# A change to a kernel

A Trainium2 kernel in Tile. Each change is traced through the code before it is run; then its result is given, and at the end why.

## The inputs

From the reference program:

~~~python
D_MODEL = 1024
BATCH = 1
SEQ = 512
DEPTH = 1
CHUNK = 64
D_MIX = 2 * D_MODEL
SSD_WIDTH = D_MIX // 2
SSD_HEAD_DIM = 64
SSD_HEADS = SSD_WIDTH // SSD_HEAD_DIM
SSD_GROUPS = 2
SSD_HPG = SSD_HEADS // SSD_GROUPS
SSD_STATE = 128
SSD_CONV = 4
SSD_CONV_CH = SSD_WIDTH + 2 * SSD_GROUPS * SSD_STATE
SC_WIDTH = D_MIX - SSD_WIDTH
SC_GROUP_DIM = 64
SC_GROUPS = SC_WIDTH // SC_GROUP_DIM
SC_CONV = 3
IN_COLS = SSD_WIDTH + SSD_CONV_CH + SSD_HEADS + 3 * SC_WIDTH
N_EXPERT_GROUPS = 4
EXPERTS_PER_GROUP = 8
N_EXPERTS = N_EXPERT_GROUPS * EXPERTS_PER_GROUP
TOP_K_IN_GROUP = 2
D_FF_EXPERT = D_MODEL // 2
EXPERT_BLOCK = 128
EPS = 1e-6
GRID_W = 64
CTX_LEN = 256
ATT_HEADS = 16
ATT_KV_HEADS = 4
ATT_HEAD_DIM = 64
ATT_GROUP = ATT_HEADS // ATT_KV_HEADS
WINDOW = 128
ATT_BLOCK = 128
ROPE_BASE = 10000.0
ATT_SCALE = ATT_HEAD_DIM ** -0.5
ML_HEADS = 4
ML_QK_DIM = 128
ML_V_DIM = 256
ML_CHUNK = 128
D_FF = 2816
CONV_W = 3
NEG_INF = -1e30
ATT_Q_W = ATT_HEADS * ATT_HEAD_DIM
def setup_inputs(seed=0):
    out = dict(first_inputs(seed))
    for name, value in second_inputs(seed + 1).items():
        if name != "x":
            out[name + "_2"] = value
    return out
def setup_inputs(seed=0):
    import zlib
    import numpy as np
    out = dict(_drawn_inputs(seed))
    spreads = {}
    factors = {'ssd_conv_b': 3.81,
     'ssd_norm': 2.984,
     'final_norm': 2.77,
     'ctx_2': 3.579,
     'b_mod_2': 2.816,
     'norm1_w_2': 8.0,
     'q_norm_w_2': 8.0,
     'k_norm_w_2': 8.0,
     'attn_sink_2': 8.0,
     'ml_norm_w_2': 49.777,
     'norm2_w_2': 8.0,
     'conv_b_2': 8.0}
    for name, (base, spread) in spreads.items():
        noise = np.random.default_rng([zlib.crc32(name.encode()), seed]).standard_normal(out[name].shape)
        drawn = base * np.exp(spread * noise) if base else spread * noise
        out[name] = jnp.asarray(drawn.astype(out[name].dtype))
    for name, factor in factors.items():
        out[name] = (out[name] * factor).astype(out[name].dtype)
    return out
~~~

## The kernel

This version passes the check below. Parts that the changes do not touch are left out, as marked.

~~~python
from collections import deque
from contextlib import ExitStack
from itertools import chain, cycle, islice
import numpy as np
import concourse.bass as bass
import concourse.tile as tile
from concourse import mybir
from concourse.bass import ds
from concourse._compat import with_exitstack
F32 = mybir.dt.float32
F32R = mybir.dt.float32r
BF16 = mybir.dt.bfloat16
# ... lines 13 to 19 left out
P = 128
T = 512
D = 1024
NT = 4
# ... lines 24 to 28 left out
        self.at = {}
        self.n = 0
    def add(self, name, n):
        self.at[name] = (self.n, n)
# ... lines 33 to 96 left out
    def tile(self, shape, dt, tag="", name=None, **kw):
        if tag in self.rows:
            return self.rows[tag][0:shape[0], 0:shape[1]]
        return self.pool.tile(shape, dt, tag=tag, name=name, **kw)
class K:
# ... lines 102 to 141 left out
    def pool(self, name, bufs=1, side="right"):
# ... lines 143 to 148 left out
    def dense(self, parts, mode, evac, cols=512, nt=NT, tick=None, eng=None, halves=False, blocks=None):
# ... lines 150 to 159 left out
        for src, hi, lo, nk in parts:
            for k0 in range(0, nk, kb):
# ... lines 162 to 165 left out
                for k1 in range(0, kn, ks):
                    wh = self.wsp.tile([P, ks, cols], F32R, tag="wh", name="wh")
                    wl = self.wsp.tile([P, ks, cols], F32R, tag="wl", name="wl")
                    self.split(wh, wl, w[:, k1:k1 + ks, :], eng[k // ks % 2] if type(eng) is tuple else eng)
# ... lines 170 to 172 left out
                    if whole and k1 + ks < kn:
                        continue
                    todo = [(i, v, a, b) for a, b in (((0, half), (half, n)) if cut else ((0, n),))
                            for v in ws for i in range(nb)]
                    if whole and not cut:
                        for _ in tick:
                            pass
                        todo.sort(key=lambda o: o[0])
                    for m, (i, (kw, kt, wh, wl), a, b) in enumerate(todo):
                        for kk in range(ks):
                            for j, (x, y) in enumerate(((wh, hi), (wh, lo), (wl, hi))):
                                st = kt + kk == 0 and j == 0 and i % per == 0 and a == 0
                                sp = kt + kk == tot - 1 and j == 2
                                if mode == "T":
                                    x, y = x[:, kk, i * P:(i + 1) * P], y[:, kw + kk, a:b]
                                else:
                                    x, y = y[:, kw + kk, i * P:(i + 1) * P], x[:, kk, a:b]
                                nc.tensor.matmul(ps[i][:, a:b], x, y, start=st, stop=sp,
                                                 skip_group_check=(per > 1 or halves))
                        if whole and not cut and m % len(ws) == len(ws) - 1:
                            evac(i, ps[i])
                            next(blocks)
                    if whole and not cut:
                        return
                    ws = []
                    if tick is not None:
                        next(tick, None)
        for i in range(nb):
            evac(i, ps[i])
    def run(self):
        self.setup()
        self.phase_a()
        self.phase_b()
        self.phase_c()
    def setup(self):
        nc, tc, a, ctx = self.nc, self.tc, self.a, self.ctx
        self.loaded = deque()
        self.const = ctx.enter_context(tc.tile_pool(name="const", bufs=1, side="left"))
        self.ring = ctx.enter_context(tc.tile_pool(name="ring", bufs=3, side="left"))
        self.dram = ctx.enter_context(tc.tile_pool(name="dram", bufs=1, space=DRAM))
        self.mm = self.psum("mm", 4)
        self.aux = self.psum("aux", 4)
        self.mst = self.const.tile([P, 8, 257], F32, name="ml_state")
        self.mcf = self.const.tile([ROWS, 1], F32, name="ml_m")
        self.xpool = self.pool("xp", side="left")
        self.x = self.xpool.tile([P, NT, D], F32, name="x_res")
        self.pv = self.const.tile([P, PV.n], F32, name="pv")
        self.ringa = self.pool("ringa", bufs=2, side="left")
        self.set_rings([(self.ring, 3), (self.ringa, 2)])
        self.wide = self.pool("wide")
        self.cst = self.const.tile([P, CS.n], F32, name="cst")
        cut = CS["ident"].stop
        load = nc.sync.dma_start
        load(self.x[:, 0, :], a["x"][0, 0 * P:1 * P, :])
        load(self.x[:, 1, :], a["x"][0, 1 * P:2 * P, :])
        load(self.cst[:, 0:cut], a["cst"][:, 0:cut])
        load(self.pv, a["pv"])
        w0 = self.load_w(a["w_in"][0][0:512, 2048:2560])
        self.loaded.append(w0)
        load(self.x[:, 2, :], a["x"][0, 2 * P:3 * P, :])
        load(self.x[:, 3, :], a["x"][0, 3 * P:4 * P, :])
        load(self.cst[:, cut:], a["cst"][:, cut:])
        self.ident = self.cst[:, CS["ident"]]
        self.tri = self.cst[:, CS["tri"]]
        self.ones = self.cst[:, CS["ones"]]
        self.rw = self.const.tile([P, RW.n], F32, name="rw")
        self.mhalf = self.const.tile([P, 8], F32, name="mhalf")
        nc.vector.memset(self.mhalf, -0.5)
        self.rsel = self.const.tile([GR, ROWS], F32R, name="rsel")
        nc.vector.tensor_copy(self.rsel, self.cst[0:GR, CS["rsel"]])
        self.mod = self.dram.tile([2, 6 * D], F32, name="mod")
        self.xd = self.dram.tile([T, D], F32, name="x_spill")
        self.ad = self.dram.tile([2, P, 8, T], F32R, name="att_spill")
        self.gd = self.dram.tile([P, 8, T], F32, name="gate_spill")
        self.yd = self.dram.tile([P, 8, T], F32, name="y_spill")
        self.ye = self.dram.tile([YROWS, D], F32, name="y_rows")
        self.hd = self.dram.tile([T, D], F32, name="h_rows")
        self.mod_at = 0
    def mod_steps(self, n):
        for _ in range(n):
# ... lines 253 to 258 stand in the diff
        g, k = divmod(i, KD)
        if i == 0:
            mp = self.const
            cc = self.pv[:, PV["cc"]]
            th = mp.tile([P, 16], F32, name="cth")
            nc.scalar.activation(th, cc, AF.Tanh, scale=0.5)
            sc = mp.tile([P, 16], F32, name="csilu")
            nc.vector.scalar_tensor_tensor(sc, th, 1.0, cc, op0=ALU.add, op1=ALU.mult)
            self.cw = mp.tile([P, KD, 2, 16], F32, name="cw")
            nc.vector.tensor_scalar(self.cw.rearrange("p k r m -> p (k r) m"),
                                    sc[:, :, None].to_broadcast([P, 16, 16]), 0.5, None, op0=ALU.mult)
        if k == 0:
            self.mod_bt = self.bt_pool.tile([P, 512], F32, tag="bt", name="bt")
            for j in range(4):
                o = g * 2048 + j * 512
                nc.scalar.dma_start(self.mod_bt[32 * j:32 * j + 32, :],
                                    bass.AP(tensor=bm.tensor, offset=bm.offset + o, ap=[[0, 32], [1, 512]]))
            if g == 0:
                self.mod_ps = self.aux.tile([P, 512], F32, tag="ax", name="pmod")
        w = self.load_w(wm[P * k:P * k + P, g * 2048:g * 2048 + 2048], 1, 2048)
        if g:
            self.mod_acc(w, g, k)
            return
        ps = self.mod_ps
        for j in range(4):
            nc.tensor.matmul(ps[32 * j:32 * j + 32, :], self.cw[:, k].rearrange("p r m -> p (r m)"),
                             w[:, 0, j * 512:j * 512 + 512], start=(k == 0), stop=(k == 7),
                             skip_group_check=True)
        if k == KD - 1:
            mt = self.mod_bt
            nc.vector.tensor_add(mt, ps, mt)
            for j in range(4):
                o = g * 2048 + j * 512
                nc.scalar.dma_start(self.mod[:, o:o + 512], mt[32 * j:32 * j + 32:16, :])
# ... lines 293 to 299 stand in the diff
            if k == 0:
                nc.vector.tensor_scalar(y, x, c, None, op0=ALU.mult)
            else:
                nc.vector.scalar_tensor_tensor(y, x, c, y, op0=ALU.mult, op1=ALU.add)
        if k < KD - 1:
            return
        ps = self.aux.tile([P, 512], F32, tag="ax", name="pmod")
        for j in range(4):
            nc.tensor.matmul(ps[32 * j:32 * j + 32, :], self.ones[:, 0:32], self.macc[:, 512 * j:512 * j + 512],
                             start=True, stop=True, skip_group_check=True)
        mt = self.mod_bt
        nc.vector.tensor_add(mt, ps, mt)
        for j in range(4):
            o = g * 2048 + j * 512
            nc.scalar.dma_start(self.mod[0:1, o:o + 512], mt[32 * j:32 * j + 1, :])
    def phase_b(self):
        nc, a = self.nc, self.a
        self.kvc_alloc()
        ringm = [self.pool(f"ringm{i}", bufs=n, side="left") for i, n in enumerate((1, 2, 2))]
        bp = self.pool("b_act")
        rt = self.pool("b_rt")
        w = a["w_in_2"][0]
        ws = [self.load_w(w[k * P:(k + 4) * P, AK:AK + 512]) for k in (0, 4)]
        i = self.ring_at % 5
        turn = [p for p, _ in self.rings[i:] + self.rings[:i]]
        more = [self.bcp.tile([P, 2, 4, 512], F32, tag=t, name="ring_" + t) for t in ("s16", "bcg")]
        self.set_rings([(p, 1) for p in (ringm[1], ringm[1], *turn[:3], ringm[2], ringm[2], ringm[0], *turn[3:])])
        self.rings[0:0] = [(r[:, i], 0) for r in more for i in range(2)]
        self.loads = self.expert_loads({9: MK, 12: MV})
        self.ahead, self.rows_back = deque(), []
        self.prefetch(14)
        self.route(bp, rt, ws)
        rt.release()
        wk = self.pool("b_wk", bufs=1)
        gp = self.pool("b_gates")
        rows = RowTiles(gp, self.mst[:, 2:8], ("gic", "gfc", "gna", "gl1", "lp_sg", "lp_qg"))
        gates = chain(self.ctx_keys_norm(rows), self.ctx_gates(rows))
        def one():
            next(gates, None)
        def mk():
            self.ctx_mk([self.expert_w() for _ in range(2)])
        def mv():
            self.ctx_mv([self.expert_w() for _ in range(2)])
        def over():
            for _ in gates:
                pass
            gp.release()
            self.prefetch(14, nc.gpsimd)
            op = self.pool("ovfl")
            self.overflow(op, wk)
            op.release()
            self.ckv = self.pool("ctx_kv")
            self.cmk = self.ckv.tile([P, 2, 512], F32, name="c_mk")
            self.cmv = self.ckv.tile([P, 2, 512], F32, name="c_mv0")
        def norms():
            self.fn = self.mst[:, 2:8].rearrange("p a b -> p (a b)")[:, 0:D]
            fn = a["final_norm"]
            nc.scalar.dma_start(self.fn, bass.AP(tensor=fn.tensor, offset=fn.offset, ap=[[0, P], [1, D]]))
            self.mod_cols(wk)
        self.experts(bp, wk, ({**{i: one for i in range(1, 8)}, 11: norms},
                              {8: over, 9: mk, 12: mv}))
        for p in ringm[::-1]:
            p.release()
        cx = self.cx = self.pool("ctx2", side="left")
        self.mkc = cx.tile([P, 2, 512], F32, name="mkc")
        self.mvc = cx.tile([P, 2, 4, 257], F32, name="mvc")
        nc.gpsimd.tensor_copy(self.mkc, self.cmk)
        nc.gpsimd.tensor_copy(self.mvc[:, :, 0:2, 0:256], self.cmv.rearrange("p t (h v) -> p t h v", h=2))
        self.ckv.release()
        wk.release()
        bp.release()
        self.bcp.release()
        self.wide.release()
        self.set_rings([(self.ring, 3), (self.ringa, 2)])
    def prefetch(self, n, queue=None):
        for src in islice(self.loads, n):
            if type(src) is int:
                w = self.ring_tile().rearrange("p (k a) b -> p k (a b)", k=2)
                self.nc.sync.dma_start(w, self.ye.rearrange("(k t p) d -> t p k d", k=2, t=NT)[src])
                self.rows_back.append(w)
            else:
                self.ahead.append(self.load_w(src, rows=True, queue=queue))
    def expert_w(self):
        while not self.ahead:
            self.prefetch(1)
        return self.ahead.popleft()
    def expert_loads(self, ctx):
        a = self.a
        wg, wu, wd = a["w_gate"][0], a["w_up"][0], a["w_down"][0]
        for e0 in range(0, 32, 2):
            for src in (wg, wu):
                if e0 == 30 and src is wu:
                    yield from range(NT)
                for h in range(2):
                    for i in range(2):
                        yield src[e0 + i][h * 512:h * 512 + 512].rearrange("(p k) c -> p k c", p=P)
            for f in range(2):
                for i in range(2):
                    yield wd[e0 + i][f * 256:f * 256 + 256].rearrange("(p k) (h c) -> p (k h) c", p=P, h=2)
            if e0 // 2 in ctx:
                yield from self.ctx_w(ctx[e0 // 2])
    def kvc_alloc(self):
        self.kvp = self.pool("kvc", side="left")
        self.kc = [self.kvp.tile([P, 4, CL], F32R, name=f"kc{i}") for i in range(2)]
        self.vc = self.kvp.tile([P, 2, 256], F32, name="vc")
        self.hc = self.kvp.tile([P, KD, CL], F32, name="hcT")
        self.ck = self.mst[:, 0:2, 0:256]
# ... lines 407 to 414 stand in the diff
        nc = self.nc
        r = self.xss[:, 0, t:t + 1]
        nc.vector.tensor_add(r, r, self.xss[:, 1, t:t + 1])
        self.inv_rms(r, r, 1.0 / D)
    def route_rows(self, t):
        h = self.hrow[:, t % 2, :]
        self.nc.scalar.activation(h, self.x[:, t, :], AF.Copy, scale=self.xss[:, 0, t:t + 1])
        self.nc.scalar.dma_start(self.hd[t * P:t * P + P, :], h)
    def route_turn(self, t, hf):
        nc = self.nc
        ps = self.aux.tile([P, 4, P], F32, tag="ax", name="tps")
        for j in range(4):
            k = 4 * hf + j
            nc.tensor.transpose(ps[:, j, :], self.x[:, t, k * P:(k + 1) * P], self.ident)
        dst = self.xT[hf][:, :, t * P:(t + 1) * P]
        if hf == 0:
            nc.scalar.activation(dst, ps, AF.Copy)
        else:
            nc.vector.tensor_copy(dst, ps)
    def route_logits(self, t, hf):
        for j in range(4):
            k = 4 * hf + j
            self.nc.tensor.matmul(self.plog[:, t, :], self.xT[hf][:, j, t * P:(t + 1) * P],
                                  self.route_in[:, k, :], start=(t == 0 and k == 0),
                                  stop=(t == NT - 1 and k == KD - 1), skip_group_check=True)
    def route_first(self):
        for t in range(NT):
            self.route_turn(t, 0)
            yield
            self.route_logits(t, 0)
            yield
    def route_steps(self):
        self.route_norm(0)
        yield
        self.route_turn(0, 1)
        self.route_rows(0)
        self.route_norm(1)
        yield
        self.route_logits(0, 1)
        self.route_turn(1, 1)
        self.route_rows(1)
        self.route_norm(2)
        yield
        self.route_logits(1, 1)
        self.route_turn(2, 1)
        self.route_turn(3, 1)
        self.route_norm(3)
        yield
    def route(self, bp, rt, ws):
        nc, tc, a = self.nc, self.tc, self.a
        E = 32
        iota = self.cst[:, CS["iota"]]
        riota = self.cst[:, CS["riota"]]
        tris = rt.tile([P, P], BF16, name="tris", bufs=1)
        nc.vector.tensor_sub(tris, self.tri, self.ident)
        oneb = rt.tile([P, P], BF16, name="oneb", bufs=1)
        nc.vector.tensor_copy(oneb, self.ones)
        self.route_logits(2, 1)
        self.route_logits(3, 1)
        self.keys = self.ctx_keys(ws)
        for _ in islice(self.keys, 2):
            pass
        self.route_rows(2)
        lg = rt.tile([P, NT, 36], F32, name="lg", bufs=1)
        nc.vector.tensor_mul(lg, self.plog, self.xss[:, 0, :, None].to_broadcast([P, NT, 36]))
        self.route_rows(3)
        gl = lg[:, :, 0:4]
        el = lg[:, :, 4:36].rearrange("p t (g e) -> p t g e", g=4)
        def new(shape, tag):
            p = bp if tag in ("posm", "ov", "gsel") else rt
            return p.tile([P] + shape, F32, tag="r_" + tag, name=tag, bufs=1)
        def first_max(v, shape, tag):
            n = shape[-1]
            order = riota[:, None, :n] if len(shape) == 2 else riota[:, None, None, :n]
            order = order.to_broadcast([P] + shape)
            m = new(shape[:-1] + [1], tag + "m")
            nc.vector.tensor_reduce(m, v, op=ALU.max, axis=AX.X)
            eq = new(shape, tag + "q")
            nc.vector.tensor_tensor(eq, v, m.to_broadcast([P] + shape), op=ALU.is_equal)
            nc.vector.tensor_mul(eq, eq, order)
# ... lines 495 to 511 left out
        pp = self.aux.tile([P, NT + 1, E], F32, tag="ax", name="ppos")
# ... lines 513 to 571 left out
    def overflow(self, op, wk):
# ... lines 573 to 578 left out
        with tc.If(nov > 0), tc.For_i(0, nov, 1) as b:
            buf = self.mst[:, 2:8].rearrange("p a b -> p (a b)")
# ... lines 581 to 615 left out
            pi = self.aux.tile([P, 4], F32, tag="ax", name="oid")
# ... lines 617 to 639 left out
            for f in range(4):
# ... lines 641 to 643 left out
                for dh in range(2):
                    nc.tensor.matmul(py[dh][0:S, :], hT[:, f, 0:S], w[:, dh, :], start=(f == 0),
                                     stop=(f == 3))
            for dh in range(2):
                nc.vector.tensor_copy(y[:, dh * 512:dh * 512 + 512], py[dh][0:S, :])
            pt2 = self.aux.tile([P, NT, P], F32, tag="ax", name="oST")
# ... lines 650 to 653 left out
            for t in range(NT):
                for dh in range(2):
                    dc = slice(dh * 512, dh * 512 + 512)
# ... lines 657 to 673 left out
        pt = self.aux.tile([P, 4, P], F32, tag="ax", name="phT")
# ... lines 675 to 687 left out
        px = self.aux.tile([P, 4, n], F32, tag="ax", name="pxg")
# ... lines 689 to 699 left out
        at = [wk.tile([P, 2], I32, tag=f"at{pr}", name="at", bufs=2) for pr in range(2)]
        for pr in range(2):
            pg = self.aux.tile([P, 8], F32, tag="ax", name="pgs")
# ... lines 703 to 715 left out
            pt = self.aux.tile([P, NT, P], F32, tag="ax", name="pST")
# ... lines 717 to 719 left out
    def experts(self, bp, wk, extra):
        nc = self.nc
        SS = self.wide.tile([P, 2 * D], F32R, tag="cvb", name="SS")
        S = SS[:, 0:D].rearrange("p (t c) -> p t c", t=NT)
        ST = SS[:, D:2 * D].rearrange("p (r c) -> p r c", r=2)
        xgs = self.wide.tile([P, 2, KD, P], F32, tag="u", name="xg")
        rows = self.wide.tile([P, 2, D], F32, tag="cva", name="rows")
# ... lines 727 to 730 left out
        gs, at = self.dispatch(wk, S, 0)
# ... lines 732 to 737 left out
        for grp in range(8):
            via = grp < NVIA
            for pr in range(2):
# ... lines 741 to 768 left out
                elif grp < 7:
# ... lines 770 to 775 left out
                py = [self.mm.tile([P, 512], F32, tag="mm", name=f"pyd{dh}") for dh in range(2)]
                for f in range(4):
                    if f % 2 == 0:
                        ws = [self.expert_w() for i in range(2)]
                    for dh in range(2):
                        for i in range(2):
                            nc.tensor.matmul(py[dh][64 * i:64 * i + 64, :], hT[:, f, 64 * i:64 * i + 64],
                                             ws[i][:, f % 2 * 2 + dh, :], start=(f == 0), stop=(f == 3),
# ... lines 784 to 792 left out
                else:
                    yhl = self.wide.tile([P, 2, D], F32R, tag="cva", name="yhl")
                    yh, yl = yhl[:, 0, :], yhl[:, 1, :]
                    for dh in range(2):
                        dc = slice(dh * 512, dh * 512 + 512)
                        nc.scalar.activation(yh[:, dc], py[dh], AF.Copy, scale=g1)
                        nc.vector.scalar_tensor_tensor(yl[:, dc], py[dh], g1, yh[:, dc].bitcast(F32),
# ... lines 800 to 811 left out
    def combine(self, ST, yh, yl):
        nc = self.nc
        for t in range(NT):
            for dh in range(2):
                dc = slice(dh * 512, dh * 512 + 512)
                po = self.aux.tile([P, 512], F32, tag="ax", name="pcomb")
# ... lines 818 to 838 left out
    def phase_a_body(self, act, wk):
# ... lines 840 to 843 left out
        for t in range(NT):
            junk = self.wide.tile([P, D], F32, tag=("cva", "cvb")[t % 2], name="xsq")
# ... lines 846 to 850 left out
            ps = self.aux.tile([P, 2, 2, P], F32, tag="ax", name="tps")
# ... lines 852 to 875 left out
        bcg = self.bcp.tile([P, 8, T], F32, tag="bcg", name="bcg")
# ... lines 877 to 893 left out
        zero = self.wide.tile([P, 2, D], F32, tag="u", name="zero_rows")
# ... lines 895 to 901 left out
        self.mod_steps(1)
        psd = self.aux.tile([32, T], F32, tag="ax", name="psd")
# ... lines 904 to 910 left out
        for g in range(2):
            yg = ys[:, 4 * g:4 * g + 4, :]
            self.dense([(w_in[:, 1024 + 512 * g:1536 + 512 * g], hi, lo, KD)], "T", conv4(4 * g, yg),
                       tick=ssd[0] if g else None)
            self.mod_steps(2)
# ... lines 916 to 920 left out
        for half in range(2):
            u = self.wide.tile([P, 4, T], F32, tag="u", name="u")
            cv = self.wide.tile([P, 4, T], F32, tag=("cva", "cvb")[half], name="cv")
# ... lines 924 to 928 left out
                nc.vector.tensor_scalar(cv[:, i, :], u[:, i, :], scw[:, 2, c:c + 1], None, op0=ALU.mult)
                for j in range(1, 3):
                    nc.vector.scalar_tensor_tensor(cv[:, i, j:], u[:, i, :T - j], scw[:, 2 - j, c:c + 1],
                                                   cv[:, i, j:], op0=ALU.mult, op1=ALU.add)
            stat = self.aux.tile([P, T], F32, tag="ax", name="stat")
            def ev_b(i, ps):
                nc.vector.tensor_mul(cv[:, i, :], cv[:, i, :], ps)
                if i == 3:
                    nc.scalar.activation(u, cv, AF.Square)
                    for j in range(4):
                        nc.tensor.matmul(stat[32 * j:32 * j + 32, :], gsum, u[:, j, :], start=True, stop=True,
                                         skip_group_check=True)
            q = half * 512
            self.dense([(w_in[:, 3600 + q:4112 + q], hi, lo, KD)], "T", ev_c, tick=ssd)
            self.mod_steps(1 - half)
            self.dense([(w_in[:, 4624 + q:5136 + q], hi, lo, KD)], "T", ev_v, tick=ssd)
            self.mod_steps(1 - half)
            self.dense([(w_in[:, 2576 + q:3088 + q], hi, lo, KD)], "T", ev_b, tick=ssd)
            if half == 0:
                for _ in ssd:
                    pass
                chi[1] = self.bcp.tile([P, 8, T], F32R, tag="s16", name="cat_hi1")
                clo[1] = self.bcp.tile([P, 8, T], F32R, tag="bcg", name="cat_lo1")
            self.mod_steps(1 - half)
            rs = wk.tile([P, T], F32, tag="rz", name="rs")
            self.inv_rms(rs, stat, 1.0 / 64)
            rsh = wk.tile([P, T], F32R, tag="xe", name="rsh")
            rsl = wk.tile([P, T], F32R, tag="xe", name="rsl")
            nc.scalar.activation(rsh, rs, AF.Copy)
            nc.vector.scalar_tensor_tensor(rsl, rsh.bitcast(F32), self.cst[:, CS["gneg"]], rs, op0=ALU.mult,
                                           op1=ALU.add)
            for i in range(4):
                pb = self.aux.tile([P, T], F32, tag="ax", name="pb")
                k4 = slice(32 * i, 32 * i + 4)
                nc.tensor.matmul(pb, gid[k4].rearrange("p a b -> p (a b)"), rsl[k4], start=True, stop=True)
                c = 4 * half + i
                nc.vector.scalar_tensor_tensor(cv[:, i, :], cv[:, i, :],
                                               pv[:, PV["sc_norm"]][:, c:c + 1], pb,
                                               op0=ALU.mult, op1=ALU.mult)
                self.split(chi[1][:, c, :], clo[1][:, c, :], cv[:, i, :])
        self.ctx_in = self.ctx_norm()
        for g in range(2):
            pz = self.aux.tile([P, T], F32, tag="ax", name="pz")
            zs = wk.tile([P, T], F32, tag="xe", name="zs")
            def ev_z(i, ps):
                c = 4 * g + i
                th = wk.tile([P, T], F32, tag="cth", name="zth")
                nc.scalar.activation(th, ps, AF.Tanh, scale=0.5)
                sz = wk.tile([P, T], F32, tag="cacc", name="sz")
                nc.vector.scalar_tensor_tensor(sz, th, 1.0, ps, op0=ALU.add, op1=ALU.mult)
                nc.vector.scalar_tensor_tensor(ys[:, c, :], ys[:, c, :], 0.5, sz, op0=ALU.mult,
                                               op1=ALU.mult)
                if i == 0:
                    nc.scalar.activation(zs, ys[:, c, :], AF.Square)
                    return
                sq = wk.tile([P, T], F32, tag="cth", name="sq")
                nc.scalar.activation(sq, ys[:, c, :], AF.Square)
                nc.gpsimd.tensor_add(zs, zs, sq)
                if i == 3:
                    nc.tensor.matmul(pz, self.ones, zs, start=True, stop=True)
            self.dense([(w_in[:, g * 512:g * 512 + 512], hi, lo, KD)], "T", ev_z)
            self.mod_steps(2)
            rz = wk.tile([P, T], F32, tag="rz", name="rz")
            self.inv_rms(rz, pz, 1.0 / 512)
            if g == 0:
                rz0 = rz
        chi[0] = self.ahl.tile([P, 8, T], F32R, tag="hi", name="cat_hi0")
        clo[0] = self.ahl.tile([P, 8, T], F32R, tag="lo", name="cat_lo0")
        for c in range(8):
            nc.vector.scalar_tensor_tensor(ys[:, c, :], ys[:, c, :], pv[:, PV["ssd_norm"]][:, c:c + 1],
                                           rz0 if c < 4 else rz, op0=ALU.mult, op1=ALU.mult)
            self.split(chi[0][:, c, :], clo[0][:, c, :], ys[:, c, :])
        for t in range(NT):
            nc.sync.dma_start(self.x[:, t, :], a["x"][0, t * P:(t + 1) * P, :])
        w_out = a["w_out"][0]
        self.xss = self.const.tile([P, 2, NT], F32, name="x_squares")
        for dh in range(2):
            def ev_o(i, ps):
                xs = self.x[:, i, dh * 512:dh * 512 + 512]
                nc.vector.tensor_add(xs, xs, ps)
# ... lines 1009 to 1021 stand in the diff
        nc.vector.tensor_scalar(out, ss, scale, EPS, op0=ALU.mult, op1=ALU.add)
        root = nc.scalar.activation(out, out, AF.Sqrt)
        nc.vector.reciprocal(out, out)
        return root
    def headnorm(self, wk, src, nh, w, out):
        nc = self.nc
        n = nh * 64
        def h3(ap):
            return ap.rearrange("p (h d) -> p h d", h=nh)
        sq = wk.tile([P, n], F32, tag="hq", name="hsq")
        r = self.head_rstd(wk, src, sq, nh)
        nc.vector.tensor_mul(h3(sq), h3(src), r[:, :, None].to_broadcast([P, nh, 64]))
        nc.vector.tensor_mul(h3(out), h3(sq), w[:, None, :].to_broadcast([P, nh, 64]))
    def head_rstd(self, wk, src, sq, nh):
        nc = self.nc
        nc.scalar.activation(sq, src, AF.Square)
        ss = wk.tile([P, nh], F32, tag="hss", name="hss")
        nc.vector.tensor_reduce(ss, sq.rearrange("p (h d) -> p h d", h=nh), op=ALU.add, axis=AX.X)
        return self.rstd(wk, ss, nh, 1.0 / 64)
    def headnorm_rope(self, wk, src, nh, rope, t, r):
        nc = self.nc
        n = nh * 64
        cw, sw = rope
        def h3(ap):
            return ap.rearrange("p (h d) -> p h d", h=nh)
        sb = wk.tile([P, n], F32, tag="hb", name="hb", bufs=1)
        for h in range(2):
            a, b = slice(32 * h, 32 * h + 32), slice(32 - 32 * h, 64 - 32 * h)
            nc.gpsimd.tensor_mul(h3(sb)[:, :, a], h3(src)[:, :, b], sw[:, t, None, a].to_broadcast([P, nh, 32]))
        out = wk.tile([P, n], F32, tag="kr", name="kr", bufs=2)
        nc.vector.tensor_mul(h3(out), h3(src), cw[:, t, None, :].to_broadcast([P, nh, 64]))
        nc.vector.tensor_add(out, out, sb)
        nc.vector.tensor_mul(h3(out), h3(out), r[:, :, None].to_broadcast([P, nh, 64]))
        return out
    def k_stack(self, wk, kr, dst, cols, bufs=1):
        nc = self.nc
        for pr in range(2):
            ks = wk.tile([P, 2, 2, 2, 64], F32R, tag="ks", name="ks", bufs=bufs)
            src = kr[:, pr * 128:pr * 128 + 128].rearrange("p (h d) -> p h d", h=2)
            src = src[:, :, None, :].to_broadcast([P, 2, 2, 64])
            nc.scalar.activation(ks[:, :, 0], src, AF.Copy)
            nc.vector.tensor_sub(ks[:, :, 1], src, ks[:, :, 0].bitcast(F32))
            pt = self.aux.tile([P, 2, 2, P], F32, tag="ax", name="pks")
            for h in range(2):
                for j in range(2):
                    nc.tensor.transpose(pt[:, h, j, :],
                                        ks[:, h, j].rearrange("p r d -> p (r d)").bitcast(F32), self.ident)
            for j in range(2):
                nc.scalar.activation(dst[j][:, 2 * pr:2 * pr + 2, cols], pt[:, :, j, :], AF.Copy)
    def gate_rows(self, wk, rp, hi, lo, n, tag, tags=("gwp", "gwh", "gwl")):
        nc, a = self.nc, self.a
        wm = wk.tile([P, KD, 16], F32, tag="gw", name="gw")
        nc.scalar.dma_start(wm, a["w_in_2"][0][:, MG:MG + 16].rearrange("(k p) c -> p k c", p=P))
        w4 = wm.rearrange("p k (d x h) -> p k d x h", d=2, x=2)
        ps = self.aux.tile([P, 512], F32, tag="ax", name="pgr")
        for k0 in range(0, KD, 4):
            ks = slice(k0, k0 + 4)
            wp = wk.tile([P, 4, 4, 32], F32, tag=tags[0], name="gwp")
            nc.vector.memset(wp, 0.0)
            for d in range(2):
                for x in range(2):
                    nc.vector.tensor_copy(wp[:, :, 2 * x + d, 0:4], w4[:, ks, d, x, :])
            if lo is None:
                for k in range(4):
                    nc.tensor.matmul(ps[:, :n], wp[:, k].rearrange("p j c -> p (j c)"), hi[:, k0 + k, :],
                                     start=(k0 + k == 0), stop=(k0 + k == KD - 1))
                continue
            wh = wk.tile([P, 4, P], F32R, tag=tags[1], name="gwh")
            wl = wk.tile([P, 4, P], F32R, tag=tags[2], name="gwl")
            self.split(wh, wl, wp.rearrange("p k j c -> p k (j c)"))
            for k in range(4):
                for j, (x, y) in enumerate(((wh, hi), (wh, lo), (wl, hi))):
                    nc.tensor.matmul(ps[:, :n], x[:, k, :], y[:, k0 + k, :], start=(k0 + k == 0 and j == 0),
                                     stop=(k0 + k == KD - 1 and j == 2))
        b = self.pv[:, PV["mlb"]]
        gi = rp.tile([ROWS, n], F32, tag="gi" + tag, name="gi")
        nc.vector.tensor_scalar(gi, ps[0:ROWS, :n], b[0:ROWS], None, op0=ALU.add)
        gf = rp.tile([ROWS, n], F32, tag="gf" + tag, name="gf")
        nc.vector.tensor_scalar(gf, ps[64:64 + ROWS, :n], b[64:64 + ROWS], None, op0=ALU.add)
        na = wk.tile([ROWS, n], F32, tag="gna", name="gna")
# ... lines 1102 to 1107 left out
    def ml_rows(self, rp, gi, gf, n, init, tag):
# ... lines 1109 to 1115 left out
        for d in range(2):
# ... lines 1117 to 1123 left out
            nc.vector.tensor_tensor_scan(v(m[r, :]), v(gf[r, :]), v(gi[r, :]),
                                         0.0 if init is None else init[r, :], op0=ALU.add, op1=ALU.max)
# ... lines 1126 to 1131 left out
    def ml_prev(self, rp, mo, nc_, init, tag):
# ... lines 1133 to 1136 left out
        if init is not None:
# ... lines 1138 to 1150 left out
        pt = self.aux.tile([P, k, ROWS], F32, tag="ax", name="pu")
# ... lines 1152 to 1167 left out
        ps = self.aux.tile([P, 32], F32, tag="ax", name="pmc")
# ... lines 1169 to 1173 left out
    def norm_mod(self, pool, src, i, t0, hi, lo, sums=None):
# ... lines 1175 to 1177 left out
        if sums is None:
# ... lines 1179 to 1188 left out
            ps = self.aux.tile([P, 2, 2, P], F32, tag="ax", name="tps")
# ... lines 1190 to 1207 left out
    def ctx_norm(self):
        nc, a = self.nc, self.a
        W = self.wide
        rows = W.tile([P, 2, D], F32, tag="u", name="crows")
        ar, br = rows[:, 0, :], rows[:, 1, :]
        xc = W.tile([P, 2, D], F32, tag="cva", name="xc")
        hc = self.hcn = W.tile([P, 2, D], F32, tag="cvb", name="hc")
# ... lines 1215 to 1236 left out
                ps = self.aux.tile([P, 4, P], F32, tag="ax", name="tps")
# ... lines 1238 to 1245 left out
    def ctx_dense(self, ws, evac, tick=None):
        for _ in self.ctx_dense_steps(ws, evac):
            if tick is not None:
                next(tick, None)
# ... lines 1250 to 1300 left out
        pb = self.aux.tile([P, 8, 4], F32, tag="ax", name="pml")
# ... lines 1302 to 1315 left out
    def ctx_state(self, cx, tick):
# ... lines 1317 to 1322 left out
        self.ctx_dense([self.load_w(w[k * P:(k + 4) * P, MV + 512:MV + 1024]) for k in (0, 4)], ev, tick)
        for i in range(2):
            for d in range(2):
                c = i if d == 0 else 1 - i
                for h in range(4):
# ... lines 1328 to 1331 left out
                    ps = self.aux.tile([P, 257], F32, tag="ax", name="pst")
                    nc.tensor.matmul(ps, kw, mv[:, c, h, :], start=True, stop=True)
                    C = self.mst[:, j, :]
# ... lines 1335 to 1339 left out
                    next(tick, None)
# ... lines 1341 to 1369 left out
    def att_stage(self, ph, hi, lo, w):
# ... lines 1371 to 1414 left out
        def block(c0, n, nh, evac, tick):
# ... lines 1416 to 1418 left out
            for c in range(0, 512, n):
# ... lines 1420 to 1427 left out
                self.dense([(w[:, c0 + c:c0 + c + n], hi, lo, KD)], "N", ev, cols=n, tick=tick)
# ... lines 1429 to 1449 left out
                    pq = self.aux.tile([P, 4, P], F32, tag="ax", name="pqs")
# ... lines 1451 to 1482 left out
        def several(gen, n):
            while True:
# ... lines 1485 to 1502 left out
        self.aux = self.psum("att", 2)
        self.mm = self.psum("mm", 2)
        qst = pa.tile([P, 8, T], F32R, tag="qst", name="qst")
        steps = attend(0, raw, rs, qst)
        n = (9, 8, 9, 9, 10)
        for g in range(2):
            self.dense(cols(MQ, g), "T", to_T(self.mqT, g, 1.0), cols=256, eng=(nc.gpsimd, nc.vector), tick=several(steps, n[0]))
        raw, rs = block(AQ + 512, 256, 8, ev_q, several(steps, n[2]))
        for _ in steps:
            pass
        qst = pa.tile([P, 8, T], F32R, tag="qst", name="qst")
        steps = attend(1, raw, rs, qst)
        for g in range(4):
            self.dense(cols(GA, g), "T", to_dram(g), cols=256, tick=several(steps, n[3 + g // 2]))
        for _ in steps:
# ... lines 1518 to 1522 left out
        self.aux = self.psum("aux", 4)
# ... lines 1524 to 1570 left out
            pt = self.aux.tile([P, 4, P], F32, tag="ax", name="ppt")
# ... lines 1572 to 1580 left out
            po = self.aux.tile([P, 2, P], F32, tag="ax", name="pav")
# ... lines 1582 to 1627 left out
            pS = self.aux.tile([P, NT, P], F32, tag="ax", name="pS")
# ... lines 1629 to 1636 left out
                pM = self.aux.tile([P, NT, P], F32, tag="ax", name="pM")
# ... lines 1638 to 1644 left out
                pW = self.aux.tile([P, NT, P], F32, tag="ax", name="pW")
# ... lines 1646 to 1654 left out
    def ml_stage(self, ph, hi, lo, w):
        nc, a = self.nc, self.a
        pao = self.pool("c_ao", side="left")
        at = [pao.tile([P, 8, T], F32R, name=f"attT{j}") for j in range(2)]
        py = self.pool("c_y", side="left")
# ... lines 1660 to 1664 left out
        self.dense([(w[:, MK:MK + 512], hi, lo, KD)], "T", ev_mk, tick=decays)
        def slow():
            while True:
                next(decays, None)
# ... lines 1669 to 1681 left out
            pk = self.aux.tile([P, 4, P], F32, tag="ax", name="pk")
# ... lines 1683 to 1686 left out
        for hf in range(2):
# ... lines 1688 to 1690 left out
            self.dense([(w[:, MV + 512 * hf:MV + 512 * hf + 512], hi, lo, KD)], "N", ev, tick=slowly)
# ... lines 1692 to 1695 left out
        for i in range(NT):
            for h in range(4):
                for d in range(2):
# ... lines 1699 to 1701 left out
                    C = self.mst[:, j, :]
                    pn = self.aux.tile([P, 257], F32, tag="ax", name="pn")
# ... lines 1704 to 1719 left out
                        pst = self.aux.tile([P, 257], F32, tag="ax", name="pst")
# ... lines 1721 to 1752 left out
        for b in range(2):
            def ev_o(t, ps):
# ... lines 1755 to 1760 left out
            self.dense([(w[:, MO + 512 * b:MO + 512 * b + 512], hi, lo, KD)], "N", ev_o)
# ... lines 1762 to 1780 left out
        for th in range(2):
            ts = slice(2 * P * th, 2 * P * th + 2 * P)
            for dh in range(2):
                dc = slice(dh * 512, dh * 512 + 512)
                def ev_o2(t, ps):
# ... lines 1786 to 1789 left out
                    nc.scalar.activation(tmp, xs, AF.Square, accum_out=self.xss[:, dh, 2 * th + t:2 * th + t + 1])
                self.dense([(wo[:, dc], self.yth[:, :, ts], self.ytl[:, :, ts], KD)], "N", ev_o2, nt=2,
                           tick=first if th else None)
# ... lines 1793 to 1795 left out
    def branch(self, wk, wb, bh, bl, first, gth, tick=None):
        nc = self.nc
        for b in range(2):
            if first:
# ... lines 1800 to 1803 left out
                self.dense_att(wb[:, 512 * b:512 * b + 512], bh, bl, ev_y, tick)
# ... lines 1805 to 1817 left out
    def dense_att(self, src, bh, bl, evac, tick):
# ... lines 1819 to 1829 left out
        self.dense([(src, bh, bl, KD)], "T", evac, tick=tick)
# ... lines 1831 to 1836 left out
    def ffn_stage(self):
# ... lines 1838 to 1861 left out
        for b in range(6):
# ... lines 1863 to 1877 left out
            self.mm = next(mms)
            self.dense([(wu[:, c0:c0 + n * P], hi, lo, KD)], "T", ev_a, cols=n * P, halves=(b == 0))
            c0 += NFF * P
            self.mm = next(mms)
# ... lines 1882 to 1886 left out
        for dh in range(2):
            dc = slice(dh * 512, dh * 512 + 512)
            def ev_o(t, ps):
# ... lines 1890 to 1894 left out
            self.mm = next(mms)
            self.dense([(wd[:, dc], fh, fl, NFF)], "N", ev_o)
# ... lines 1897 to 1902 left out
    def ssd_dt(self, act, wk, psd):
        nc = self.nc
        H = 16
        dtT = wk.tile([32, T], F32, tag="rz", name="dtT")
        nc.vector.tensor_scalar(dtT, psd, self.pv[0:32, PV["dt_bias"]], None, op0=ALU.add)
        pt = self.aux.tile([P, NT, 32], F32, tag="ax", name="ptd")
        for c in range(NT):
            nc.tensor.transpose(pt[:, c, :], dtT[:, c * P:(c + 1) * P], self.ident[0:32, 0:32])
        N = NT * H
        def s(tag):
            return act.tile([P, N], F32, tag="s_" + tag, name=tag)
# ... lines 1914 to 1921 left out
        self.log1p(act, y, l1p, N, "dt")
# ... lines 1923 to 1930 left out
        pac = self.aux.tile([P, 2, N], F32, tag="ax", name="pac")
# ... lines 1932 to 1944 left out
        pr = self.aux.tile([P, T], F32, tag="ax", name="pr")
# ... lines 1946 to 1969 left out
            pb = self.aux.tile([P, NT, P], F32, tag="ax", name="pB")
            pg = self.aux.tile([P, NT, P], F32, tag="ax", name="pG")
# ... lines 1972 to 1978 left out
    def ssd(self, act, wk, bcg, yg, hid, g):
# ... lines 1980 to 1986 left out
        s16 = self.bcp.tile([P, 8, T], F32, tag="s16", name="ssd_xdt_prev")
# ... lines 1988 to 1992 left out
        for c in range(NT):
            px = self.aux.tile([P, 8, 64], F32, tag="ax", name="px")
# ... lines 1995 to 1997 left out
            if c == NT - 1:
                yield
                continue
            xe = wk.tile([P, 512], F32, tag="xe", name="xe")
            nc.vector.tensor_mul(h8(xe), h8(s16[:, c, :]), b8(d2e3[:, c, hs]))
            pst = self.aux.tile([P, 512], F32, tag="ax", name="pst")
# ... lines 2004 to 2013 left out
            py = self.aux.tile([P, T], F32, tag="ax", name="py")
# ... lines 2015 to 2017 left out
                pr = self.aux.tile([P, T], F32, tag="ax", name="prow")
# ... lines 2019 to 2106 left out
~~~

## The check

Each version is built for the chip and then run in the instruction-level simulator with its race detector on. The run must end, and the outputs must be finite and agree with the reference within bounds. A version can fail by a data race, a semaphore race, a deadlock, NaN or inf, wrong values, a read of memory that it has not written, or a refusal by the build. The simulator fills memory that was never written with NaN and refuses most reads of bytes that still belong to an earlier tile. Tile gives a tile its slot at its first write; tiles of one tag take their slots in the order in which the code first writes them, while other ready work may be reordered; a deadlock over slots is found when the kernel is built.

## Change 1, to the kernel above

~~~diff
--- before.py
+++ after.py
@@ -253,6 +253,18 @@
             if self.mod_at < 24:
                 self.mod_step(self.mod_at)
                 self.mod_at += 1
+    def mod_between(self, n, steps):
+        while True:
+            if n:
+                self.mod_steps(1)
+                n -= 1
+            elif next(steps, self) is self:
+                return
+            else:
+                yield
+                continue
+            next(steps, None)
+            yield
     def mod_step(self, i):
         nc, a = self.nc, self.a
         wm, bm = a["w_mod_2"][0], a["b_mod_2"]
@@ -293,7 +305,7 @@
     def mod_acc(self, w, g, k):
         nc = self.nc
         if k == 0:
-            self.macc = self.wide.tile([P, 2048], F32, tag="cvb", name="mod_acc")
+            self.macc = self.mst.rearrange("p a b -> p (a b)")[:, 0:2048]
         c = self.cw[:, k, 0, 0:1]
         for h in range(2):
             x, y = w[:, 0, 1024 * h:1024 * h + 1024], self.macc[:, 1024 * h:1024 * h + 1024]
@@ -407,8 +419,8 @@
         self.cew = self.kvp.tile([P, 2, 8], F32, name="c_ew")
         self.cbc = self.kvp.tile([P, 8, 4], F32, name="c_bc")
     def route_alloc(self):
+        self.plog = self.aux.tile([P, NT, 36], F32, tag="ax", name="plog")
         self.hrow = self.wide.tile([P, 2, D], F32, tag="cvb", name="h_out")
-        self.plog = self.aux.tile([P, NT, 36], F32, tag="ax", name="plog")
         self.xT = [self.wide.tile([P, 4, T], F32, tag="cva", name="xT"),
                    self.mst.rearrange("p a b -> p (a b)")[:, 0:4 * T].rearrange("p (k t) -> p k t", k=4)]
     def route_norm(self, t):
@@ -1009,13 +1021,12 @@
                 junk = wk.tile([P, T], F32, tag="cth", name="xsq")
                 nc.scalar.activation(junk, xs, AF.Square, accum_out=self.xss[:, dh, i:i + 1])
             dcol = slice(dh * 512, dh * 512 + 512)
-            self.mod_steps(6)
             if dh:
                 for _ in self.ctx_in:
                     pass
                 self.route_alloc()
             self.dense([(w_out[1024:2048, dcol], chi[1], clo[1], KD), (w_out[0:1024, dcol], chi[0], clo[0], KD)],
-                       "N", ev_o, tick=self.route_first() if dh else self.ctx_in,
+                       "N", ev_o, tick=self.mod_between(6, self.route_first() if dh else self.ctx_in),
                        blocks=self.route_steps() if dh else None)
     def inv_rms(self, out, ss, scale):
         nc = self.nc
~~~

### Trace

1. The hunks, in order.
 - `mod_between(n, steps)`: a new generator. It runs one `mod_steps(1)` per trip while `n` is nonzero and advances `steps` in the same trip. It touches whatever `mod_step` touches, among them ring slots, `bt`, `ax` PSUM tiles and DRAM `mod`.
 - `mod_acc`: `self.macc` moves from a `wide` tile of tag `cvb` to flat columns 0:2048 of `self.mst`.
 - `route_alloc`: the `plog` tile call moves above the `hrow` call.
 - The w_out loop: `self.mod_steps(6)` goes, and the tick becomes `self.mod_between(6, ...)`.

2. Counting the mod steps. Before the w_out loop the calls are 1, then 2+2 in the conv loop, then 1+1+1 in half 0 and 0 in half 1 (`1 - half`), then 2+2 in the z loop. That is 12, so `mod_at` is 12. The loop must supply i = 12..17 and then 18..23. With `divmod(i, KD)` and KD = 8, group 1 is i = 8..15 and group 2 is i = 16..23.

3. Running `mod_between(6, ctx_in)` by hand. Trip 1: n = 6, `mod_steps(1)` issues i = 12, n = 5, the `elif` and `else` are skipped, `next(steps, None)` runs, yield. Trip 6: i = 17, n = 0, yield. Trip 7, if `steps` has not run out: `next(steps, self)` advances `steps` once, then `yield; continue`, so there is no second advance. On exhaustion the sentinel returns and the generator ends. `steps` therefore still advances once per tick. `self.mod_steps` takes only the count, so the call is legal.

4. Do the dh = 0 ticks number at least six? With `blocks=None` the printed tail does not drain the tick; each k1 trip gives one `next(tick, None)`. If there were only four ticks, i = 16 and 17 would move into dh = 1's budget and i = 22, 23 would never run, leaving `mod[:, 4096:]` unwritten. The lines that set `kb`, `ks` and `whole` are left out. The printed evidence is that the whole path keeps several entries: `if whole and k1 + ks < kn: continue`, then `m % len(ws) == len(ws) - 1`, so at 512 columns ks appears smaller than the block. The other 512-column weights are loaded four K tiles at a time (`w[k * P:(k + 4) * P, ...]`). Two parts of eight K tiles then make 16/ks trips: 8 with ks = 2, 16 with ks = 1. Both exceed 6. The count is inferred, not printed, and leaves some risk.

5. The dh = 1 count. Ticks come per k1 trip, and the final whole block does `for _ in tick: pass` before its matmuls. This empties `mod_between`: any mod steps left are issued, then `route_first` is run out and the sentinel returns. i = 23 is therefore issued however few ticks came earlier.

6. Does `self.macc` collide with `xT[1]`? Both are flat columns 0:2048 of `mst`. `xT[1]` is written by `route_turn(t, 1)`, which only `route_steps` calls, and `route_steps` advances only at `next(blocks)`. In the whole path that follows the drain of step 5. `route_first` calls `route_turn(t, 0)` and `route_logits(t, 0)`, which use `xT[0]` in `cva`. So the last read of `macc`, the four `pmod` matmuls at i = 23, precedes the first `xT[1]` write in program order. Both are views of one live tile, so Tile records the write-after-read and places the wait. The overlap is ordered.

7. Other users of `mst` between i = 8 and i = 23. The printed ones are `self.ck` in `kvc_alloc`, `RowTiles` and `fn` in phase_b, `buf` in `overflow`, and the states in later stages; all come after phase_a. No printed line of `ssd`, `ctx_norm` or the conv code names it. The suspicion has nothing to stand on in the visible lines.

8. Shape and first write. `mst` is [P, 8, 257], flat 2056 columns; 0:2048 fits. At k = 0 both halves are written in full by `tensor_scalar(y, x, c, ...)`, so no unwritten bytes are read at k = 1..7. At i = 16 the overwrite follows group 1's matmul reads at i = 15; Tile orders that too. `c` and the operands are all SBUF starting at partition 0, so VectorE's two-SBUF-input quadrant warning from the Trainium skill's VectorE page does not apply. The TensorE moving slices are 512 fp32 wide with one bank of output.

9. Slot order of `cvb`. Formerly group 2's `macc` held the single `cvb` slot from i = 16 until i = 23, and `hc` of `ctx_norm` had to wait. That tile is gone from the tag, so the order is the `cv` of half 1, `hc`, `hrow`. `hrow` is first written in `route_steps`, after `for _ in self.ctx_in: pass`. Removing a tenant adds no wait.

10. PSUM tag `ax`, four slots. In dh = 1 `plog` stays live from `route_logits(0, 0)`, with `tps` tiles turning over and one `pmod` at i = 23. `pmod` is released by `tensor_add(mt, ps, mt)`, which waits on nothing of `plog`. Two slots would be enough beside `plog`. Since a slot is taken at first write, moving the `plog` call changes nothing. The `pmod` matmuls use `start=True` on separate 32-partition quadrants; the PSUM page clears bits per bank and quadrant, and the dense accumulators are in `mm`, other banks. Interleaving them into an open dense group clears none of its bits.

11. Ring slots. A mod load [P, 1, 2048] now falls between k1 trips of a dense block whose weight is still being read. Five slots stand in the two ring pools. A slot's next tenant waits for readers issued earlier or still to come; the remaining reads are splits of the earlier weight, which depend on its load and on `wsp` slots, never on the mod tile. The mod tile's own readers are VectorE operations on `macc` and `cw`. No cycle forms. The number of loads is unchanged, so `ring_at % 5` in phase_b is too.

12. Does a reader of `mod` now run too soon? `ctx_norm` is partly left out. Row 1 of `mod` is written only by group 0's `self.mod[:, o:o + 512]`, finished at i = 7; groups 1 and 2 write row 0 alone. A context norm needing its own row therefore has it. `mod_cols` is called in phase_b, after i = 23. Tile also tracks the DRAM tile.

13. Abandoning dh = 0's `mod_between`, if it were still open, would close only the wrapper; `self.ctx_in` is held by `self`, and anything left of it is drained in dh = 1 before `route_alloc`.

14. Weighing. No fault is certain on the printed lines. The riskiest new access is `macc` in `mst` under `xT[1]`, closed by `for _ in tick: pass` before the first `next(blocks)`. The remaining doubt is the unprinted tick count of dh = 0, where a count below six would bring unwritten `mod` columns. The forecast is a pass.

Verdict before the run: it passes the check (chance of passing: 87 in 100).

### Result

The version passed the check. It also gave the right result on a Trainium2 chip.

## Why change 1 passed

A near version deadlocked:

~~~text
DeadlockException: Deadlock detected!
Tile ring_s16_3249 (needed by I-3251, InstDMACopy from kernel.py::136) is waiting for a slot of tag 's16' of pool 'a_bc' (bufs=1); all of that tag's slots are held by cat_hi1_1697.
Tile ring_bcg_3250 (needed by I-3253, InstDMACopy from kernel.py::136) is waiting for a slot of tag 'bcg' of pool 'a_bc' (bufs=1); all of that tag's slots are held by cat_lo1_1698.
Tile mod_acc_2731 (needed by I-2732, InstTensorScalarPtr from kernel.py::313) is waiting for a slot of tag 'cvb' of pool 'wide' (bufs=1); all of that tag's slots are held by hc_2565.
[cut]
~~~

From that version to this one:

~~~diff
--- before.py
+++ after.py
@@ -306,5 +306,5 @@
         nc = self.nc
         if k == 0:
-            self.macc = self.wide.tile([P, 2048], F32, tag="cvb", name="mod_acc")
+            self.macc = self.mst.rearrange("p a b -> p (a b)")[:, 0:2048]
         c = self.cw[:, k, 0, 0:1]
         for h in range(2):
@@ -420,6 +420,6 @@
         self.cbc = self.kvp.tile([P, 8, 4], F32, name="c_bc")
     def route_alloc(self):
+        self.plog = self.aux.tile([P, NT, 36], F32, tag="ax", name="plog")
         self.hrow = self.wide.tile([P, 2, D], F32, tag="cvb", name="h_out")
-        self.plog = self.aux.tile([P, NT, 36], F32, tag="ax", name="plog")
         self.xT = [self.wide.tile([P, 4, T], F32, tag="cva", name="xT"),
                    self.mst.rearrange("p a b -> p (a b)")[:, 0:4 * T].rearrange("p (k t) -> p k t", k=4)]
~~~

The place most likely to break is the one-slot `cvb` tag of pool `wide`. The old `self.mod_steps(6)` issued i = 12 to 17 before the dh = 0 `dense` advanced `ctx_in`, so group 2's `mod_acc`, first written at i = 16, came before `hc` in the tag.

`mod_between` turns that round. By the trip that issues i = 16, `steps` has been advanced four times, so `hc` can own the slot already. The near version kept `self.macc = self.wide.tile([P, 2048], F32, tag="cvb", name="mod_acc")`, and its message says so: `mod_acc_2731` waits for `cvb`, held by `hc_2565`. What kept `hc` from release lies in left-out lines or the cut part. The `s16` and `bcg` waits on `cat_hi1` and `cat_lo1` are likely downstream.

Here `self.macc = self.mst.rearrange("p a b -> p (a b)")[:, 0:2048]` needs no slot, so that wait cannot arise. The bytes are shared with `xT[1]`, but i = 23 has been issued by the time `for _ in tick: pass` ends, before the first `next(blocks)`, and only the second one reaches `route_turn(0, 1)`. The slot rule comes from the message and the check's text. The `plog` move appears inert, since a slot is taken at first write; that move alone was not run.

The trace in hindsight. The forecast was right. Step 6 decided the new sharing: `macc` is read out before `xT[1]` is written. Step 9 reached the tag that matters, noting that group 2's `macc` left `cvb`, but it did not follow how `mod_between` would have put `hc` ahead of it; the near run shows that risk.

Recounted: 1 + 4 + 3 + 4 = 12 mod steps before the w_out loop, leaving 12 to 23; 2056 flat columns hold 0:2048.

Step 4 rested on an inferred `ks`, steps 7 and 12 partly on left-out lines, and step 10's "Two slots would be enough" on an estimate. The pass settles those doubts for this version's outcome, though not the tick count itself.

To carry over. When work issued in one block is interleaved with a generator, recompute the first-write order of every tile in a one-slot tag that both use. If a tile moves into shared storage instead, find the line that finishes its last read before the next user's first write.
